# A change to a kernel

A Trainium2 kernel in raw Bass for eight cores. Each change is traced through the code before it is run; then its result is given, and at the end why.

## The inputs

From the reference program:

~~~python
D_MODEL = 2048
BATCH = 8
SEQ = 2048
DEPTH = 1
RET_HEADS = 4
RET_HEAD_DIM = 256
RET_WIDTH = RET_HEADS * RET_HEAD_DIM
RET_CHUNK = 128
RET_ROPE_THETA = 10000.0
MOBA_HEADS = 8
MOBA_HEAD_DIM = 128
MOBA_WIDTH = MOBA_HEADS * MOBA_HEAD_DIM
MOBA_BLOCK = 256
MOBA_TOPK = 3
MOBA_Q_CHUNK = 64
ROPE_THETA = 500000.0
ROT_DIM = MOBA_HEAD_DIM // 4
D_FF = 5632
CONV_WIDTH = 3
EPS = 1e-6
IN_SIZES = (RET_WIDTH, RET_WIDTH, RET_WIDTH, RET_WIDTH,
            MOBA_WIDTH, MOBA_WIDTH, MOBA_WIDTH,
            D_MODEL, D_MODEL)
IN_TOTAL = sum(IN_SIZES)
def setup_inputs(seed: int = 0) -> dict:
    key = jax.random.key(seed)
    ks = jax.random.split(key, 14)
    f32 = jnp.float32
    def normal(k, shape, scale):
        return jax.random.normal(k, shape, f32) * scale
    def gain(k, shape):
        return 1.0 + 0.05 * jax.random.normal(k, shape, f32)
    return {
        "x": jax.random.normal(ks[0], (BATCH, SEQ, D_MODEL), f32),
        "attn_norm_w": gain(ks[1], (DEPTH, D_MODEL)),
        "w_in": normal(ks[2], (DEPTH, D_MODEL, IN_TOTAL), D_MODEL ** -0.5),
        "ret_norm_w": gain(ks[3], (DEPTH, RET_WIDTH)),
        "w_ret_up": normal(ks[4], (DEPTH, RET_WIDTH, D_MODEL), RET_WIDTH ** -0.5),
        "w_moba_up": normal(ks[5], (DEPTH, MOBA_WIDTH, D_MODEL), MOBA_WIDTH ** -0.5),
        "w_out": normal(ks[6], (DEPTH, D_MODEL, D_MODEL), D_MODEL ** -0.5),
        "ffn_norm_w": gain(ks[7], (DEPTH, D_MODEL)),
        "w_ffn_up": normal(ks[8], (DEPTH, D_MODEL, 2 * D_FF), D_MODEL ** -0.5),
        "conv_w": normal(ks[9], (DEPTH, CONV_WIDTH, 2 * D_FF), CONV_WIDTH ** -0.5),
        "conv_b": normal(ks[10], (DEPTH, 2 * D_FF), 0.01),
        "w_ffn_down": normal(ks[11], (DEPTH, D_FF, D_MODEL), D_FF ** -0.5),
        "final_norm_w": gain(ks[12], (D_MODEL,)),
    }
~~~

## The kernel

This version passes the check below. Parts that the changes do not touch are left out, as marked.

~~~python
import math
from contextlib import ExitStack
import numpy as np
import ml_dtypes
import concourse.bass as bass
import concourse.mybir as mybir
from concourse.bass_utils import run_bass_kernel_spmd
F32 = mybir.dt.float32
BF16 = mybir.dt.bfloat16
AF = mybir.ActivationFunctionType
ALU = mybir.AluOpType
AX = mybir.AxisListType
S = 2048
D = 2048
NT = 16
KC = 16
DFF = 5632
NFF = 44
IN_TOTAL = 11264
OFF_RQ, OFF_RK, OFF_RV, OFF_RG, OFF_MQ, OFF_MK, OFF_MV, OFF_GR, OFF_GM = (
    0, 1024, 2048, 3072, 4096, 5120, 6144, 7168, 9216)
# ... lines 22 to 28 stand in the diff
        self.step = step
        self.n = 0
        self.counts = book.setdefault(name, {})
        self.final = book["final"]
    def mark(self, *event):
        self.n += self.step
        self.counts[event] = self.n
        return self.sem, self.step
    def also(self, *event):
        self.counts[event] = self.n
    def at(self, *event):
        return self.sem, (self.counts[event] if self.final else 1)
# ... lines 41 to 103 left out
def sb_size(shape, dtype):
    n = 4 if dtype is F32 else 2
    for d in shape[1:]:
        n *= d
    return (n + 63) // 64 * 64
def lay(nc, k, base, specs):
    for name, shape, dtype in specs:
        k.tile[name] = nc.alloc_sbuf_tensor_at(name, list(shape), dtype, offset=base)
        base += sb_size(shape, dtype)
    assert base <= 229344, base
    return base
def ring(name, n, shape, dtype):
    return [(f"{name}{i}", shape, dtype) for i in range(n)]
def place_tiles(nc, k):
# ... lines 118 to 134 left out
    lay(nc, k, h, [
        ("r_cos", [128, S], F32), ("r_sin", [128, S], F32), ("r_dt", [128, 4, 128], F32), ("r_zeta", [128, 4], F32),
        ("r_epsq", [128, 4, 512], F32), ("r_retw", [128, 8], F32), ("r_qT", [128, 2, S], BF16),
        ("r_kT", [128, 2, S], BF16), ("r_vT", [128, 2, S], BF16), ("r_kTok", [128, NT, 256], BF16),
# ... lines 139 to 157 stand in the diff
    k.psum_full = one("psum_full")
    k.act_out = one("act_out")
    k.dve_out = one("dve_out")
    k.w_in = [one(f"w_in{i}", 16) for i in range(NW)]
    k.const_in = one("const_in", 16)
    k.x_in = [one(f"x_in{i}", 16) for i in range(2)]
    k.swap_in = one("swap_in", 16)
    k.om_out = [one(f"om_out{i}", 16) for i in range(2)]
    k.or_out = one("or_out", 16)
# ... lines 167 to 183 stand in the diff
    for h in range(8):
        for what, off in (("mq", OFF_MQ), ("mk", OFF_MK), ("mv", OFF_MV)):
            plan.append(((what, h), d["w_in"], off + h * 128, KC))
    for h in range(4):
        for what, off in (("rq", OFF_RQ), ("rk", OFF_RK), ("rv", OFF_RV), ("rg", OFF_RG)):
# ... lines 189 to 198 left out
    k.w_plan = plan
    k.w_index = {key: i for i, (key, _, _, _) in enumerate(plan)}
def pe_weights(pe, k, *key):
    i = k.w_index[key]
    pe.wait_ge(*k.w_in[i % NW].at(*key))
    return k.tile[f"wring{i % NW}"]
def pe_norm(pe, k):
    ident = k.tile["ident"]
    pe.wait_ge(*k.const_in.at("base"))
    for t in range(NT):
        xn = k.tile[f"p_xn{t % 2}"]
        pe.wait_ge(*k.dve_out.at("p_xn", t))
        for half in range(2):
            bank = 2 * (t % 2) + half
            pv = k.ps[bank][:].bitcast(BF16)
            if t >= 2:
                pe.wait_ge(*k.act_out.at("p_hT", t - 2, half))
            for c8 in range(8):
                c = half * 8 + c8
                mm = pe.transpose(pv[:, c8 * 128:(c8 + 1) * 128], xn[:, c * 128:(c + 1) * 128], ident[:])
            mm.then_inc(*k.psum_full.mark("p_tr", t, half))
def pe_project(pe, k, wt, bank, j, acts, nk=KC):
    for kc in range(nk):
        mm = pe.matmul(k.ps[bank][:, :], wt[:, kc, :], acts[:, kc, j * 512:(j + 1) * 512],
                       start=(kc == 0), stop=(kc == nk - 1))
    return mm
def pe_moba_heads(pe, k, h):
    T, s = k.tile, h % 2
    for what in ("mq", "mk", "mv"):
        wt = pe_weights(pe, k, what, h)
# ... lines 229 to 243 left out
    for half in range(2):
        pv = k.ps[half][:].bitcast(BF16)
# ... lines 246 to 251 left out
    T, s = k.tile, h % 2
# ... lines 253 to 259 left out
        mm = pe.matmul(k.ps[2][:, t * 8:(t + 1) * 8], T[f"m_qT{s}"][:, t * 128:(t + 1) * 128], T[f"m_kmb{s}"][:, 0:8],
                       start=True, stop=True)
    mm.then_inc(*k.psum_full.mark("m_bscore", h))
def pe_moba_bias(pe, k, h):
    T = k.tile
# ... lines 265 to 276 left out
    T, s = k.tile, h % 2
    j, i = PAIRS[p]
    bank = 4 + p % 2
# ... lines 280 to 286 left out
    mm = pe.matmul(k.ps[bank][:, :], T["m_ind"][:, i // 2, :], T["m_biasT"][:, j * 512:(j + 1) * 512],
                   start=False, stop=not diag)
    if diag:
        mm = pe.matmul(k.ps[bank][:, :], T["ident"][:], T["m_cm"][:, i - 4 * j, :], start=False, stop=True)
    mm.then_inc(*k.psum_full.mark("m_S", h, p))
def pe_moba_att(pe, k, h):
    T, s = k.tile, h % 2
# ... lines 294 to 296 left out
    for p, (j, i) in enumerate(PAIRS):
# ... lines 298 to 303 left out
        E = T[f"m_E{p % 3}"]
        pe.matmul(k.ps[6][:, :], T[f"m_vtok{s}"][:, i, :], E[:], start=(i == 0), stop=last)
        mm = pe.matmul(k.ps[7][:, :], T["ones"][:], E[:], start=(i == 0), stop=last)
# ... lines 307 to 325 left out
        base = 2 * (j % 2)
# ... lines 327 to 337 left out
    T = k.tile
    for what, src in (("r_kTok", "r_kT"), ("r_vtok", "r_vT")):
# ... lines 340 to 354 left out
    T, st = k.tile, n % 2
    cs = slice(n * 128, (n + 1) * 128)
# ... lines 357 to 361 left out
        mm = pe.matmul(k.ps[st][:, 0:128], T["r_kT"][:, c, cs], T["r_qT"][:, c, cs], start=(c == 0), stop=(c == 1))
# ... lines 363 to 370 left out
def pe_ret_b(pe, k, h, n):
    T, st = k.tile, n % 2
    cs = slice(n * 128, (n + 1) * 128)
# ... lines 374 to 380 left out
    for ec in range(2):
        reg = k.ps[4 + st][:, ec * 128:(ec + 1) * 128]
        mm = pe.matmul(reg, T["r_vtok"][:, n, ec * 128:(ec + 1) * 128], T[f"r_PT{st}"][:], start=True, stop=(n == 0))
        if n > 0:
            for c in range(2):
                mm = pe.matmul(reg, T[f"r_Wb{st}"][:, c * 256 + ec * 128:c * 256 + (ec + 1) * 128], T["r_qT"][:, c, cs],
                               start=False, stop=(c == 1))
    mm.then_inc(*k.psum_full.mark("r_O", h, n))
def pe_ret(pe, k):
    T = k.tile
    pe.wait_ge(*k.act_out.at("end", "moba"))
    pe.wait_ge(*k.dve_out.at("end", "moba"))
    for h in range(4):
# ... lines 394 to 404 left out
        for j in range(4):
# ... lines 406 to 409 left out
            for c in range(2):
                mm = pe.matmul(k.ps[j][:, :], T["ones"][:], T["r_vT"][:, c, sl], start=(c == 0), stop=(c == 1))
            mm.then_inc(*k.psum_full.mark("r_ssq", h, j))
    k.psum_full.also("end", "ret")
def pe_merge(pe, k):
    T = k.tile
    pe.wait_ge(*k.act_out.at("end", "ret"))
    pe.wait_ge(*k.dve_out.at("end", "ret"))
    pe.wait_ge(*k.or_in.at("all"))
    pe.wait_ge(*k.om_in.at("all"))
    it = 0
    for c in range(KC):
        ws = [pe_weights(pe, k, what, c) for what in ("gr", "gm", "ru", "mu")]
        for j in range(4):
            base = 4 * (it % 2)
            if it >= 2:
                pe.wait_ge(*k.act_out.at("g_sg", it - 2))
                pe.wait_ge(*k.dve_out.at("g_tt", it - 2))
            pe_project(pe, k, ws[0], base, j, T["hT"])
            pe_project(pe, k, ws[1], base + 1, j, T["hT"]).then_inc(*k.psum_full.mark("g_gate", it))
            pe_project(pe, k, ws[2], base + 2, j, T["g_orA"], 8)
            pe_project(pe, k, ws[3], base + 3, j, T["g_omA"], 8).then_inc(*k.psum_full.mark("g_up", it))
            it += 1
# ... lines 433 to 494 stand in the diff
    pe_ret(pe, k)
    pe_merge(pe, k)
    pe_out(pe, k)
    pe_ffn_up(pe, k)
    pe_ffn_down(pe, k)
def act_rms(act, k, pre, t, xt, junk):
    ss, sd = k.tile[f"{pre}_ss"], k.tile[f"{pre}_sd"]
    act.activation(out=junk[:], in_=xt[:], func=AF.Square, accum_out=ss[:, t:t + 1]).then_inc(
        *k.act_out.mark(f"{pre}_ss", t))
    act.wait_ge(*k.act_out.at(f"{pre}_ss", t))
    act.activation(out=sd[:, t:t + 1], in_=ss[:, t:t + 1], func=AF.Sqrt, scale=1.0 / D,
                   bias=k.tile["epst"][:, 0:1]).then_inc(*k.act_out.mark(f"{pre}_sd", t))
def act_norm(act, k):
    T = k.tile
    act.wait_ge(*k.dve_out.at("eps"))
    for t in range(NT):
        act.wait_ge(*k.x_in[t % 2].at(t))
        act_rms(act, k, "p", t, T[f"p_xt{t % 2}"], T["p_junk"])
        for half in range(2):
            pv = k.ps[2 * (t % 2) + half][:].bitcast(BF16)
# ... lines 515 to 520 left out
    T, s = k.tile, h % 2
    for what, dst in (("mq", f"m_qT{s}"), ("mk", f"m_kT{s}")):
# ... lines 523 to 538 left out
    T = k.tile
# ... lines 540 to 564 left out
def act_ret(act, k):
    T = k.tile
# ... lines 567 to 571 left out
    for h in range(4):
        for what, dst, func in (("rv", "r_vT", AF.Copy), ("rg", "r_gs", AF.Silu)):
# ... lines 574 to 585 left out
        for n in range(NT):
# ... lines 587 to 591 left out
            act.activation(out=T["r_oraw"][:, :, n * 128:(n + 1) * 128],
                           in_=k.ps[4 + n % 2][:, 0:256].rearrange("p (c n) -> p c n", n=128), func=AF.Copy).then_inc(
# ... lines 594 to 600 left out
def act_merge(act, k):
    T = k.tile
    act.wait_ge(*k.psum_full.at("end", "ret"))
    act.wait_ge(*k.dve_out.at("end", "ret"))
    act.wait_ge(*k.or_out.at("all"))
    for it in range(4 * KC):
# ... lines 607 to 670 stand in the diff
    act_ret(act, k)
    act_merge(act, k)
    act_out_stage(act, k)
    act_ffn_up(act, k)
    act_final(act, k)
def dve_rstd(dve, k, pre, t, xt, wbc, out, *done):
    sd, rstd = k.tile[f"{pre}_sd"], k.tile[f"{pre}_rstd"]
    dve.wait_ge(*k.act_out.at(f"{pre}_sd", t))
    dve.reciprocal(rstd[:, t:t + 1], sd[:, t:t + 1]).then_inc(*k.dve_out.mark(f"{pre}_rstd", t))
    dve.wait_ge(*k.dve_out.at(f"{pre}_rstd", t))
    return dve.scalar_tensor_tensor(out=out[:], in0=xt[:], scalar=rstd[:, t:t + 1], in1=wbc[:], op0=ALU.mult,
                                    op1=ALU.mult)
def dve_norm(dve, k):
    T = k.tile
# ... lines 685 to 695 left out
    T, s = k.tile, h % 2
    rr, rp = T["m_rr"], T["m_rp"]
    for what, dst in (("mq", f"m_qT{s}"), ("mk", f"m_kT{s}")):
# ... lines 699 to 720 left out
    for half in range(2):
# ... lines 722 to 726 left out
    T = k.tile
# ... lines 728 to 754 left out
    T, s = k.tile, h % 2
# ... lines 756 to 767 left out
    T = k.tile
# ... lines 769 to 784 left out
    T = k.tile
# ... lines 786 to 804 left out
def dve_ret(dve, k):
    T = k.tile
# ... lines 807 to 812 left out
    for h in range(4):
# ... lines 814 to 847 left out
        for j in range(4):
# ... lines 849 to 857 left out
            for ec in range(2):
                ch = h * 2 + ec
                dve.scalar_tensor_tensor(out=T[f"r_tmp{ec}"][:], in0=T["r_oraw"][:, ec, sl],
                                         scalar=T["r_retw"][:, ch:ch + 1], in1=T["r_nrm"][:], op0=ALU.mult,
                                         op1=ALU.mult).then_inc(*k.dve_out.mark("r_normed", h, j, ec))
                dve.wait_ge(*k.dve_out.at("r_normed", h, j, ec))
                dve.tensor_tensor(out=T["r_kT"][:, ec, sl], in0=T[f"r_tmp{ec}"][:], in1=T["r_gs"][:, ec, sl],
                                  op=ALU.mult).then_inc(*k.dve_out.mark("r_or_half", h, j, ec))
            k.dve_out.also("r_or", h, j)
    k.dve_out.also("end", "ret")
def dve_merge(dve, k):
    T = k.tile
    dve.wait_ge(*k.psum_full.at("end", "ret"))
    dve.wait_ge(*k.act_out.at("end", "ret"))
    dve.wait_ge(*k.or_out.at("all"))
    for c in range(KC):
        mc = T[f"g_mgc{c % 2}"]
        for j in range(4):
            it = 4 * c + j
# ... lines 877 to 956 stand in the diff
    dve_ret(dve, k)
    dve_merge(dve, k)
# ... lines 959 to 965 stand in the diff
        if i >= NW:
            pool.wait_ge(*k.psum_full.at("used", *k.w_plan[i - NW][0]))
# ... lines 968 to 996 stand in the diff
def sp_norm(sp, k):
    d = k.dram
    sp_const(sp, k, (("ident", d["c_ident"]), ("ones", d["c_ones"]),
# ... lines 1000 to 1003 left out
        sp.dma_start(out=k.tile[f"p_xt{t % 2}"][:], in_=d["x"][t * 128:(t + 1) * 128, :]).then_inc(
            *k.x_in[t % 2].mark(t))
def sp_moba(sp, k):
    T, d = k.tile, k.dram
# ... lines 1008 to 1014 left out
        for what in ("mq", "mk"):
# ... lines 1016 to 1022 left out
        sp.dma_start(out=k.om[h * 128:(h + 1) * 128, :], in_=T[f"m_oout{h % 2}"][:]).then_inc(*k.om_out[h % 2].mark(h))
# ... lines 1024 to 1027 left out
    T, d = k.tile, k.dram
# ... lines 1029 to 1041 left out
def sp_merge(sp, k):
    T = k.tile
    sp.wait_ge(*k.psum_full.at("end", "ret"))
    sp.wait_ge(*k.act_out.at("end", "ret"))
    sp.wait_ge(*k.dve_out.at("end", "ret"))
    sp.wait_ge(*k.or_out.at("all"))
# ... lines 1048 to 1137 stand in the diff
    sp_ret(sp, k)
    sp_merge(sp, k)
# ... lines 1140 to 1146 stand in the diff
    k = Kern()
    k.dram = {}
    def din(name, shape, dt=F32):
        k.dram[name] = nc.dram_tensor(name, list(shape), dt, kind="ExternalInput").ap()
# ... lines 1151 to 1166 left out
    k.dram["out"] = nc.dram_tensor("out", [S, D], F32, kind="ExternalOutput").ap()
    def scratch(name, shape, dt):
        return nc.dram_tensor(name, list(shape), dt, kind="Internal").ap()
    k.om = scratch("scr_om", [1024, S], BF16)
    k.oret = scratch("scr_or", [1024, S], BF16)
# ... lines 1172 to 1178 stand in the diff
        place_tiles(nc, k)
        place_signals(nc, k, stack, book)
        pe_program(nc.tensor, k)
        act_program(nc.scalar, k)
# ... lines 1183 to 1210 left out
def kernel(**inputs):
# ... lines 1212 to 1215 left out
    for b in range(8):
        mm = dict(shared)
# ... lines 1218 to 1221 left out
~~~

## The check

Each version is built for the chip and then run in the instruction-level simulator with its race detector on. The run must end, and the outputs must be finite and agree with the reference within bounds. A version can fail by a data race, a semaphore race, a deadlock, NaN or inf, wrong values, a read of memory that it has not written, or a refusal by the build. The simulator fills memory that was never written with NaN and refuses most reads of bytes that still belong to an earlier tile.

## Change 1, to the kernel above

~~~diff
--- before.py
+++ after.py
@@ -22,7 +22,7 @@
 EPS = 1e-6
 NEG = -30000.0
 SCALE = 128.0 ** -0.5
-NW = 8
+NW = 6
 class Signal:
     def __init__(self, nc, stack, book, name, step=1):
         self.sem = stack.enter_context(nc.semaphore(name))
@@ -139,19 +139,27 @@
         ("r_vtok", [128, NT, 256], BF16), ("r_gs", [128, 2, S], BF16), ("r_oraw", [128, 2, S], F32)]
         + ring("r_tmp", 4, [128, 512], F32) + [("r_W", [128, 512], F32)] + ring("r_Wb", 2, [128, 512], BF16)
         + ring("r_PT", 2, [128, 128], BF16) + [("r_nrm", [128, 512], F32)])
-    lay(nc, k, h, [("g_orA", [128, 8, S], BF16), ("g_omA", [128, 8, S], BF16)] + ring("g_sg", 4, [128, 512], F32)
-        + ring("g_tt", 4, [128, 512], F32) + ring("g_mgc", 2, [128, S], BF16))
-    h2 = lay(nc, k, a, [("h2T", [128, KC, S], BF16)])
-    lay(nc, k, h2, [("o_wout", [128, KC, D], BF16), ("o_wbc", [128, D], F32)] + ring("o_mgt", 2, [128, KC * 128], BF16)
-        + ring("o_xb", 2, [128, D], F32) + [("o_xn", [128, D], BF16), ("o_ss", [128, NT], F32),
-                                            ("o_sd", [128, NT], F32), ("o_rstd", [128, NT], F32)])
-    lay(nc, k, h2, [("f_convw", [128, 3 * 88], F32), ("f_convb", [128, 88], F32)]
-        + ring("f_ua", 2, [128, S + 2], F32) + ring("f_ub", 2, [128, S + 2], F32) + ring("f_ya", 2, [128, S], F32)
-        + ring("f_yb", 2, [128, S], F32) + ring("f_g", 2, [128, S], BF16))
-    lay(nc, k, a, ring("d_wd", 2, [128, NFF, 512], BF16) + ring("d_gtt", 3, [128, NFF * 128], BF16)
-        + ring("d_x2q", 3, [128, 512], F32) + ring("d_x3q", 2, [128, 512], F32))
-    lay(nc, k, a, [("e_wbc", [128, D], F32)] + ring("e_x3t", 2, [128, D], F32) + ring("e_ot", 2, [128, D], F32) + [
-        ("e_junk", [128, D], BF16), ("e_ss", [128, NT], F32), ("e_sd", [128, NT], F32), ("e_rstd", [128, NT], F32)])
+    b = lay(nc, k, h, [("g_orA", [128, 8, S], BF16), ("g_omA", [128, 8, S], BF16)])
+    g = lay(nc, k, b, ring("g_sg", 4, [128, 512], F32))
+    w = lay(nc, k, g, ring("g_mgc", 2, [128, S], BF16))
+    m = lay(nc, k, w, [("o_wout0", [128, KC, 512], BF16), ("o_wout1", [128, KC, 512], BF16)])
+    lay(nc, k, m, [("o_mgt0", [128, 14 * 128], BF16), ("o_mgt1", [128, 14 * 128], BF16)])
+    lay(nc, k, a, [("h2T", [128, KC, S], BF16)])
+    lay(nc, k, h, [("o_wout2", [128, KC, 512], BF16), ("o_wout3", [128, KC, 512], BF16)]
+        + ring("o_xb", 3, [128, D], F32) + [("o_wbc", [128, D], F32)])
+    lay(nc, k, b, [("o_xn", [128, D], BF16), ("o_mgt2", [128, 14 * 128], BF16), ("o_ss", [128, NT], F32),
+                   ("o_sd", [128, NT], F32), ("o_rstd", [128, NT], F32)])
+    f = lay(nc, k, h, [("f_ua", [128, S + 2], F32), ("f_ub", [128, S + 2], F32)] + ring("f_ya", 3, [128, 512], F32)
+            + ring("f_yb", 3, [128, 512], F32) + [("f_convw", [128, 3 * 88], F32), ("f_convb", [128, 88], F32)])
+    f = lay(nc, k, f, ring("f_g", 2, [128, S], BF16) + ring("d_gtt", 3, [128, NFF * 128], BF16))
+    top = 229344 - sb_size([128, NFF, 512], BF16)
+    lay(nc, k, f, ring("d_xq", 2, [128, 512], F32))
+    lay(nc, k, top, [("d_wd0", [128, NFF, 512], BF16)])
+    x = lay(nc, k, a, [("d_wd1", [128, NFF, 512], BF16), ("d_wd2", [128, NFF, 512], BF16)])
+    lay(nc, k, x, [("d_xq2", [128, 512], F32), ("d_xq3", [128, 512], F32)])
+    lay(nc, k, a, ring("e_xr", 3, [128, D], F32) + [
+        ("e_wbc", [128, D], F32), ("e_junk", [128, D], BF16), ("e_ss", [128, NT], F32), ("e_sd", [128, NT], F32),
+        ("e_rstd", [128, NT], F32)])
 def place_signals(nc, k, stack, book):
     def one(name, step=1):
         return Signal(nc, stack, book, name, step)
@@ -167,17 +175,17 @@
     k.or_in = one("or_in", 16)
     k.om_in = one("om_in", 16)
     k.mg_out = [one(f"mg_out{i}", 16) for i in range(2)]
-    k.wout_in = one("wout_in", 16)
-    k.mgt_in = [one(f"mgt_in{i}", 16) for i in range(2)]
-    k.xb_in = [one(f"xb_in{i}", 16) for i in range(2)]
-    k.x2_out = [one(f"x2_out{i}", 16) for i in range(2)]
+    k.wout_in = [one(f"wout_in{i}", 16) for i in range(4)]
+    k.mgt_in = [one(f"mgt_in{i}", 16) for i in range(3)]
+    k.xb_in = [one(f"xb_in{i}", 16) for i in range(3)]
+    k.x2_out = [one(f"x2_out{i}", 16) for i in range(3)]
     k.gt_out = [one(f"gt_out{i}", 16) for i in range(2)]
-    k.wd_in = [one(f"wd_in{i}", 16) for i in range(2)]
+    k.wd_in = [one(f"wd_in{i}", 16) for i in range(3)]
     k.gtt_in = [one(f"gtt_in{i}", 16) for i in range(3)]
-    k.x2q_in = [one(f"x2q_in{i}", 16) for i in range(3)]
-    k.x3_out = [one(f"x3_out{i}", 16) for i in range(2)]
-    k.x3_in = [one(f"x3_in{i}", 16) for i in range(2)]
-    k.y_out = [one(f"y_out{i}", 16) for i in range(2)]
+    k.xq_in = [one(f"xq_in{i}", 16) for i in range(4)]
+    k.x3_out = [one(f"x3_out{i}", 16) for i in range(4)]
+    k.xr_in = [one(f"xr_in{i}", 16) for i in range(3)]
+    k.y_out = [one(f"y_out{i}", 16) for i in range(3)]
 def weight_plan(k):
     d = k.dram
     plan = []
@@ -433,62 +441,96 @@
         for what in ("gr", "gm", "ru", "mu"):
             k.psum_full.also("used", what, c)
     k.psum_full.also("end", "merge")
+OUT_ORDER = [(t, cg) for cg in range(4) for t in range(3)] + [(t, cg) for t in range(3, NT) for cg in range(4)]
+OUT_PLACE = {tc: n for n, tc in enumerate(OUT_ORDER)}
+def pe_out_tr(pe, k, t):
+    T = k.tile
+    pe.wait_ge(*k.dve_out.at("o_xn", t))
+    for half in range(2):
+        bank = 4 + 2 * (t % 2) + half
+        pv = k.ps[bank][:].bitcast(BF16)
+        if t >= 2:
+            pe.wait_ge(*k.act_out.at("o_h2T", t - 2, half))
+        for c8 in range(8):
+            c = half * 8 + c8
+            mm = pe.transpose(pv[:, c8 * 128:(c8 + 1) * 128], T["o_xn"][:, c * 128:(c + 1) * 128], T["ident"][:])
+        mm.then_inc(*k.psum_full.mark("o_tr", t, half))
 def pe_out(pe, k):
     T = k.tile
     pe.wait_ge(*k.act_out.at("end", "merge"))
-    pe.wait_ge(*k.dve_out.at("end", "merge"))
-    pe.wait_ge(*k.wout_in.at("all"))
-    for t in range(NT):
-        s = t % 2
-        pe.wait_ge(*k.mgt_in[s].at(t))
-        for cg in range(4):
-            if t >= 1:
-                pe.wait_ge(*k.dve_out.at("o_x2", t - 1, cg))
-            for kc in range(KC):
-                mm = pe.matmul(k.ps[cg][:, :], T[f"o_mgt{s}"][:, kc * 128:(kc + 1) * 128],
-                               T["o_wout"][:, kc, cg * 512:(cg + 1) * 512], start=(kc == 0), stop=(kc == KC - 1))
-            mm.then_inc(*k.psum_full.mark("o_mm", t, cg))
-        pe.wait_ge(*k.dve_out.at("o_xn", t))
-        for half in range(2):
-            bank = 4 + 2 * s + half
-            pv = k.ps[bank][:].bitcast(BF16)
-            if t >= 2:
-                pe.wait_ge(*k.act_out.at("o_h2T", t - 2, half))
-            for c8 in range(8):
-                c = half * 8 + c8
-                mm = pe.transpose(pv[:, c8 * 128:(c8 + 1) * 128], T["o_xn"][:, c * 128:(c + 1) * 128], T["ident"][:])
-            mm.then_inc(*k.psum_full.mark("o_tr", t, half))
+    for n, (t, cg) in enumerate(OUT_ORDER):
+        bank = n % 4
+        if n < 4:
+            pe.wait_ge(*k.dve_out.at("g_tt", 4 * KC - 2))
+        else:
+            pe.wait_ge(*k.dve_out.at("o_x2", *OUT_ORDER[n - 4]))
+        pe.wait_ge(*k.wout_in[cg].at("all"))
+        pe.wait_ge(*k.mgt_in[t % 3].at(t))
+        if n == 0:
+            pe.wait_ge(*k.dve_out.at("g_mg", 4 * (KC - 1) - 1))
+        for kc in range(KC):
+            if kc < 14:
+                lhsT = T[f"o_mgt{t % 3}"][:, kc * 128:(kc + 1) * 128]
+            else:
+                lhsT = T[f"g_mgc{kc % 2}"][:, t * 128:(t + 1) * 128]
+            if n == 0 and kc == 15:
+                pe.wait_ge(*k.dve_out.at("end", "merge"))
+            mm = pe.matmul(k.ps[bank][:, :], lhsT, T[f"o_wout{cg}"][:, kc, :], start=(kc == 0), stop=(kc == KC - 1))
+        mm.then_inc(*k.psum_full.mark("o_mm", t, cg))
+        if (t, cg) == (2, 3):
+            pe_out_tr(pe, k, 0)
+        elif t == 3 and cg == 1:
+            pe_out_tr(pe, k, 1)
+        elif t == 3 and cg == 3:
+            pe_out_tr(pe, k, 2)
+        elif t >= 4 and cg == 2:
+            pe_out_tr(pe, k, t - 1)
     k.psum_full.also("end", "out")
 def pe_ffn_up(pe, k):
     T = k.tile
-    pe.wait_ge(*k.act_out.at("end", "out"))
-    pe.wait_ge(*k.dve_out.at("end", "out"))
-    g = 0
     for c in range(NFF):
-        for what in ("fa", "fb"):
-            wt = pe_weights(pe, k, what, c)
-            for j in range(4):
+        wa, wb = pe_weights(pe, k, "fa", c), pe_weights(pe, k, "fb", c)
+        for j in range(4):
+            for ab, wt in enumerate((wa, wb)):
+                g = 8 * c + 2 * j + ab
+                if c == 0 and ab == 0 and j < 3:
+                    pe.wait_ge(*k.act_out.at("o_h2T", 4 * j + 3, 1))
                 if g >= 8:
                     pe.wait_ge(*k.act_out.at("f_y", g - 8))
+                elif g < 4:
+                    pe.wait_ge(*k.dve_out.at("o_x2", *OUT_ORDER[60 + g]))
+                else:
+                    pe.wait_ge(*k.act_out.at("o_h2T", 14 + (g - 4) // 2, g % 2))
                 pe_project(pe, k, wt, g % 8, j, T["h2T"]).then_inc(*k.psum_full.mark("f_up", g))
-                g += 1
-            k.psum_full.also("used", what, c)
+            if c == 0 and j == 0:
+                pe_out_tr(pe, k, NT - 1)
+        k.psum_full.also("used", "fa", c)
+        k.psum_full.also("used", "fb", c)
     k.psum_full.also("end", "ffn_up")
-SEQ7 = [(q, t) for q in range(4) for t in range(NT)]
+SEQ7 = [(q, t) for q in range(2) for t in range(NT)] + [(q, t) for t in range(NT) for q in (2, 3)]
+WD_OF = (0, 1, 2, 0)
+def gtt_load(n):
+    return n if n < 2 * NT else 2 * NT + (n - 2 * NT) // 2
 def pe_ffn_down(pe, k):
     T = k.tile
-    pe.wait_ge(*k.act_out.at("end", "ffn_up"))
     for n, (q, t) in enumerate(SEQ7):
+        g = gtt_load(n)
         if t == 0:
-            pe.wait_ge(*k.wd_in[q % 2].at(q))
-        pe.wait_ge(*k.gtt_in[n % 3].at(n))
-        if n >= 8:
+            pe.wait_ge(*k.wd_in[WD_OF[q]].at(q))
+        pe.wait_ge(*k.gtt_in[g % 3].at(g))
+        if n < 8:
+            pe.wait_ge(*k.act_out.at("f_y", 8 * NFF - 8 + n))
+        else:
             pe.wait_ge(*k.dve_out.at("d_x3", n - 8))
         for kc in range(NFF):
-            mm = pe.matmul(k.ps[n % 8][:, :], T[f"d_gtt{n % 3}"][:, kc * 128:(kc + 1) * 128], T[f"d_wd{q % 2}"][:, kc, :],
-                           start=(kc == 0), stop=(kc == NFF - 1))
+            if g < 3 and kc >= NFF - 2:
+                if n == 0:
+                    pe.wait_ge(*k.dve_out.at("f_g", kc, 3))
+                lhsT = T[f"f_g{kc % 2}"][:, t * 128:(t + 1) * 128]
+            else:
+                lhsT = T[f"d_gtt{g % 3}"][:, kc * 128:(kc + 1) * 128]
+            mm = pe.matmul(k.ps[n % 8][:, :], lhsT, T[f"d_wd{WD_OF[q]}"][:, kc, :], start=(kc == 0), stop=(kc == NFF - 1))
         mm.then_inc(*k.psum_full.mark("d_mm", n))
-    k.psum_full.also("end", "ffn_down")
 def pe_program(pe, k):
     pe_norm(pe, k)
     pe_moba(pe, k)
@@ -607,64 +649,67 @@
         base, k2 = 4 * (it % 2), 2 * (it % 2)
         act.wait_ge(*k.psum_full.at("g_gate", it))
         if it >= 2:
-            act.wait_ge(*k.dve_out.at("g_tt", it - 2))
+            act.wait_ge(*k.dve_out.at("g_mg", it - 2))
         for i in range(2):
             a = act.activation(out=T[f"g_sg{k2 + i}"][:], in_=k.ps[base + i][:, :], func=AF.Sigmoid)
         a.then_inc(*k.act_out.mark("g_sg", it))
     k.act_out.also("end", "merge")
+def act_out_tr(act, k, t):
+    for half in range(2):
+        act.wait_ge(*k.psum_full.at("o_tr", t, half))
+        act.activation(out=k.tile["h2T"][:, half * 8:(half + 1) * 8, t * 128:(t + 1) * 128],
+                       in_=k.ps[4 + 2 * (t % 2) + half][:].bitcast(BF16).rearrange("p (c n) -> p c n", n=128),
+                       func=AF.Copy).then_inc(*k.act_out.mark("o_h2T", t, half))
 def act_out_stage(act, k):
     T = k.tile
     act.wait_ge(*k.psum_full.at("end", "merge"))
     act.wait_ge(*k.dve_out.at("end", "merge"))
-    act.wait_ge(*k.mg_out[0].at("all"))
-    act.wait_ge(*k.mg_out[1].at("all"))
     for t in range(NT):
-        s = t % 2
-        for cg in range(4):
-            act.wait_ge(*k.dve_out.at("o_x2", t, cg))
+        act.wait_ge(*k.dve_out.at("o_x2", t, 3))
         if t >= 1:
             act.wait_ge(*k.psum_full.at("o_tr", t - 1, 1))
-        act_rms(act, k, "o", t, T[f"o_xb{s}"], T["o_xn"])
-        for half in range(2):
-            act.wait_ge(*k.psum_full.at("o_tr", t, half))
-            act.activation(out=T["h2T"][:, half * 8:(half + 1) * 8, t * 128:(t + 1) * 128],
-                           in_=k.ps[4 + 2 * s + half][:].bitcast(BF16).rearrange("p (c n) -> p c n", n=128),
-                           func=AF.Copy).then_inc(*k.act_out.mark("o_h2T", t, half))
-    k.act_out.also("end", "out")
+        act_rms(act, k, "o", t, T[f"o_xb{t % 3}"], T["o_xn"])
+        if t < NT - 1:
+            act_out_tr(act, k, t)
 def act_ffn_up(act, k):
     T = k.tile
     act.wait_ge(*k.psum_full.at("end", "out"))
-    act.wait_ge(*k.dve_out.at("end", "out"))
-    act.wait_ge(*k.x2_out[0].at("all"))
-    act.wait_ge(*k.x2_out[1].at("all"))
     act.wait_ge(*k.const_in.at("ffn"))
-    g = 0
     for c in range(NFF):
-        s = c % 2
-        for ab in range(2):
-            chn = ab * NFF + c
-            u, y = T[f"f_u{'ab'[ab]}{s}"], T[f"f_y{'ab'[ab]}{s}"]
-            if c >= 2:
-                act.wait_ge(*k.dve_out.at("f_tap", c - 2, ab, 0))
-                act.wait_ge(*k.dve_out.at("f_g", c - 2))
-            for j in range(4):
+        for j in range(4):
+            n = 4 * c + j
+            for ab in range(2):
+                g = 8 * c + 2 * j + ab
+                chn = ab * NFF + c
+                u, y = T["f_u" + "ab"[ab]], T[f"f_y{'ab'[ab]}{n % 3}"]
                 act.wait_ge(*k.psum_full.at("f_up", g))
+                if c >= 1:
+                    act.wait_ge(*k.dve_out.at("f_tap", c - 1, min(j + 1, 3), ab, 0))
+                elif j == 0:
+                    act.wait_ge(*k.dve_out.at("f_halo"))
                 act.activation(out=u[:, 2 + j * 512:2 + (j + 1) * 512], in_=k.ps[g % 8][:, :], func=AF.Copy).then_inc(
                     *k.act_out.mark("f_u", g))
-                act.activation(out=y[:, j * 512:(j + 1) * 512], in_=k.ps[g % 8][:, :], func=AF.Identity,
+                if n >= 3:
+                    act.wait_ge(*k.dve_out.at("f_g", (n - 3) // 4, (n - 3) % 4))
+                act.activation(out=y[:], in_=k.ps[g % 8][:, :], func=AF.Identity,
                                scale=T["f_convw"][:, 2 * 88 + chn:2 * 88 + chn + 1],
                                bias=T["f_convb"][:, chn:chn + 1]).then_inc(*k.act_out.mark("f_y", g))
-                g += 1
-        act.wait_ge(*k.dve_out.at("f_tap", c, 0, 0))
-        act.activation(out=T[f"f_ya{s}"][:], in_=T[f"f_ya{s}"][:], func=AF.Silu).then_inc(*k.act_out.mark("f_silu", c))
+            if n == 0:
+                act_out_tr(act, k, NT - 1)
+            else:
+                act_silu(act, k, n - 1)
+    act_silu(act, k, 4 * NFF - 1)
     k.act_out.also("end", "ffn_up")
+def act_silu(act, k, n):
+    y = k.tile[f"f_ya{n % 3}"]
+    act.wait_ge(*k.dve_out.at("f_tap", n // 4, n % 4, 0, 0))
+    act.activation(out=y[:], in_=y[:], func=AF.Silu).then_inc(*k.act_out.mark("f_silu", n // 4, n % 4))
 def act_final(act, k):
     T = k.tile
-    act.wait_ge(*k.psum_full.at("end", "ffn_down"))
-    act.wait_ge(*k.dve_out.at("end", "ffn_down"))
+    act.wait_ge(*k.psum_full.at("d_mm", 2 * NT - 1))
     for t in range(NT):
-        act.wait_ge(*k.x3_in[t % 2].at(t))
-        act_rms(act, k, "e", t, T[f"e_x3t{t % 2}"], T["e_junk"])
+        act.wait_ge(*k.dve_out.at("d_x3", 2 * NT + 2 * t + 1))
+        act_rms(act, k, "e", t, T[f"e_xr{t % 3}"], T["e_junk"])
 def act_program(act, k):
     act_norm(act, k)
     act_moba(act, k)
@@ -877,80 +922,86 @@
             base, k2 = 4 * (it % 2), 2 * (it % 2)
             dve.wait_ge(*k.psum_full.at("g_up", it))
             dve.wait_ge(*k.act_out.at("g_sg", it))
-            if it >= 2:
-                dve.wait_ge(*k.dve_out.at("g_mg", it - 2))
             for i in range(2):
-                a = dve.tensor_tensor(out=T[f"g_tt{k2 + i}"][:], in0=k.ps[base + 2 + i][:, :], in1=T[f"g_sg{k2 + i}"][:],
-                                      op=ALU.mult)
+                sg = T[f"g_sg{k2 + i}"]
+                a = dve.tensor_tensor(out=sg[:], in0=k.ps[base + 2 + i][:, :], in1=sg[:], op=ALU.mult)
             a.then_inc(*k.dve_out.mark("g_tt", it))
             dve.wait_ge(*k.dve_out.at("g_tt", it))
             if c >= 2 and j == 0:
                 dve.wait_ge(*k.mg_out[c % 2].at(c - 2))
-            dve.tensor_tensor(out=mc[:, j * 512:(j + 1) * 512], in0=T[f"g_tt{k2}"][:], in1=T[f"g_tt{k2 + 1}"][:],
+            dve.tensor_tensor(out=mc[:, j * 512:(j + 1) * 512], in0=T[f"g_sg{k2}"][:], in1=T[f"g_sg{k2 + 1}"][:],
                               op=ALU.add).then_inc(*k.dve_out.mark("g_mg", it))
     k.dve_out.also("end", "merge")
 def dve_out_stage(dve, k):
     T = k.tile
-    dve.wait_ge(*k.const_in.at("out"))
-    for t in range(NT):
-        s = t % 2
-        xb = T[f"o_xb{s}"]
-        dve.wait_ge(*k.xb_in[s].at(t))
-        for cg in range(4):
-            dve.wait_ge(*k.psum_full.at("o_mm", t, cg))
-            dve.tensor_tensor(out=xb[:, cg * 512:(cg + 1) * 512], in0=k.ps[cg][:, :], in1=xb[:, cg * 512:(cg + 1) * 512],
-                              op=ALU.add).then_inc(*k.dve_out.mark("o_x2", t, cg))
-        dve.wait_ge(*k.dve_out.at("o_x2", t, 3))
-        dve_rstd(dve, k, "o", t, xb, T["o_wbc"], T["o_xn"]).then_inc(*k.dve_out.mark("o_xn", t))
-    k.dve_out.also("end", "out")
+    for n, (t, cg) in enumerate(OUT_ORDER):
+        xb = T[f"o_xb{t % 3}"]
+        cs = slice(cg * 512, (cg + 1) * 512)
+        dve.wait_ge(*k.xb_in[t % 3].at(t))
+        dve.wait_ge(*k.psum_full.at("o_mm", t, cg))
+        dve.tensor_tensor(out=xb[:, cs], in0=k.ps[n % 4][:, :], in1=xb[:, cs], op=ALU.add).then_inc(
+            *k.dve_out.mark("o_x2", t, cg))
+        normed = {(2, 3): [0, 1], (3, 1): [2]}.get((t, cg), [t] if t >= 3 and cg == 3 else [])
+        for done in normed:
+            if done == 0:
+                dve.wait_ge(*k.const_in.at("out"))
+            dve_rstd(dve, k, "o", done, T[f"o_xb{done % 3}"], T["o_wbc"], T["o_xn"]).then_inc(
+                *k.dve_out.mark("o_xn", done))
 def dve_ffn_up(dve, k):
     T = k.tile
-    dve.wait_ge(*k.act_out.at("end", "out"))
-    dve.wait_ge(*k.x2_out[0].at("all"))
-    dve.wait_ge(*k.x2_out[1].at("all"))
+    dve.wait_ge(*k.psum_full.at("end", "out"))
     dve.wait_ge(*k.const_in.at("ffn"))
     for ab in "ab":
-        for s in range(2):
-            dve.memset(T[f"f_u{ab}{s}"][:, 0:2], 0.0).then_inc(*k.dve_out.mark("f_halo", ab, s))
-    dve.wait_ge(*k.dve_out.at("f_halo", "b", 1))
+        dve.memset(T["f_u" + ab][:, 0:2], 0.0).then_inc(*k.dve_out.mark("f_halo_" + ab))
+    k.dve_out.also("f_halo")
+    dve.wait_ge(*k.dve_out.at("f_halo"))
+    for s in range(3):
+        dve.wait_ge(*k.x2_out[s].at("all"))
     for c in range(NFF):
-        s = c % 2
-        for ab in range(2):
-            chn = ab * NFF + c
-            u, y = T[f"f_u{'ab'[ab]}{s}"], T[f"f_y{'ab'[ab]}{s}"]
-            dve.wait_ge(*k.act_out.at("f_y", 8 * c + 4 * ab + 3))
-            for tap in (1, 0):
-                off = tap
-                if tap == 0:
-                    dve.wait_ge(*k.dve_out.at("f_tap", c, ab, 1))
-                dve.scalar_tensor_tensor(out=y[:], in0=u[:, off:off + S], scalar=T["f_convw"][:, tap * 88 + chn:tap * 88 + chn + 1],
-                                         in1=y[:], op0=ALU.mult, op1=ALU.add).then_inc(
-                    *k.dve_out.mark("f_tap", c, ab, tap))
-        dve.wait_ge(*k.act_out.at("f_silu", c))
-        dve.wait_ge(*k.dve_out.at("f_tap", c, 1, 0))
-        if c >= 2:
-            dve.wait_ge(*k.gt_out[s].at(c - 2))
-        dve.tensor_tensor(out=T[f"f_g{s}"][:], in0=T[f"f_ya{s}"][:], in1=T[f"f_yb{s}"][:], op=ALU.mult).then_inc(
-            *k.dve_out.mark("f_g", c))
+        for j in range(4):
+            n = 4 * c + j
+            for ab in range(2):
+                chn = ab * NFF + c
+                u, y = T["f_u" + "ab"[ab]], T[f"f_y{'ab'[ab]}{n % 3}"]
+                dve.wait_ge(*k.act_out.at("f_y", 8 * c + 2 * j + ab))
+                for tap in (1, 0):
+                    if tap == 0:
+                        dve.wait_ge(*k.dve_out.at("f_tap", c, j, ab, 1))
+                    dve.scalar_tensor_tensor(out=y[:], in0=u[:, j * 512 + tap:j * 512 + tap + 512],
+                                             scalar=T["f_convw"][:, tap * 88 + chn:tap * 88 + chn + 1], in1=y[:],
+                                             op0=ALU.mult, op1=ALU.add).then_inc(
+                        *k.dve_out.mark("f_tap", c, j, ab, tap))
+            if n >= 1:
+                dve_gate(dve, k, n - 1)
+    dve_gate(dve, k, 4 * NFF - 1)
     k.dve_out.also("end", "ffn_up")
+def dve_gate(dve, k, n):
+    T, c, j = k.tile, n // 4, n % 4
+    dve.wait_ge(*k.act_out.at("f_silu", c, j))
+    dve.wait_ge(*k.dve_out.at("f_tap", c, j, 1, 0))
+    if c >= 2 and j == 0:
+        dve.wait_ge(*k.gt_out[c % 2].at(c - 2))
+    dve.tensor_tensor(out=T[f"f_g{c % 2}"][:, j * 512:(j + 1) * 512], in0=T[f"f_ya{n % 3}"][:], in1=T[f"f_yb{n % 3}"][:],
+                      op=ALU.mult).then_inc(*k.dve_out.mark("f_g", c, j))
 def dve_ffn_down(dve, k):
     T = k.tile
-    for n in range(len(SEQ7)):
+    for n, (q, t) in enumerate(SEQ7):
         dve.wait_ge(*k.psum_full.at("d_mm", n))
-        dve.wait_ge(*k.x2q_in[n % 3].at(n))
-        if n >= 2:
-            dve.wait_ge(*k.x3_out[n % 2].at(n - 2))
-        dve.tensor_tensor(out=T[f"d_x3q{n % 2}"][:], in0=k.ps[n % 8][:, :], in1=T[f"d_x2q{n % 3}"][:],
-                          op=ALU.add).then_inc(*k.dve_out.mark("d_x3", n))
-    k.dve_out.also("end", "ffn_down")
-def dve_final(dve, k):
-    T = k.tile
-    dve.wait_ge(*k.const_in.at("final"))
-    for t in range(NT):
-        s = t % 2
-        if t >= 2:
-            dve.wait_ge(*k.y_out[s].at(t - 2))
-        dve_rstd(dve, k, "e", t, T[f"e_x3t{s}"], T["e_wbc"], T[f"e_ot{s}"]).then_inc(*k.dve_out.mark("e_ot", t))
+        if q < 2:
+            xq = T[f"d_xq{n % 4}"]
+            dve.wait_ge(*k.xq_in[n % 4].at(n))
+            dve.tensor_tensor(out=xq[:], in0=k.ps[n % 8][:, :], in1=xq[:], op=ALU.add).then_inc(
+                *k.dve_out.mark("d_x3", n))
+            continue
+        xr = T[f"e_xr{t % 3}"]
+        cs = slice(q * 512, (q + 1) * 512)
+        dve.wait_ge(*k.xr_in[t % 3].at(t))
+        dve.tensor_tensor(out=xr[:, cs], in0=k.ps[n % 8][:, :], in1=xr[:, cs], op=ALU.add).then_inc(
+            *k.dve_out.mark("d_x3", n))
+        if q == 3:
+            if t == 0:
+                dve.wait_ge(*k.const_in.at("final"))
+            dve_rstd(dve, k, "e", t, xr, T["e_wbc"], xr).then_inc(*k.dve_out.mark("e_y", t))
 def dve_program(dve, k):
     dve_norm(dve, k)
     dve_moba(dve, k)
@@ -959,7 +1010,6 @@
     dve_out_stage(dve, k)
     dve_ffn_up(dve, k)
     dve_ffn_down(dve, k)
-    dve_final(dve, k)
 def pool_ring(pool, k, lo, hi):
     for i in range(lo, hi):
         key, src, col0, nk = k.w_plan[i]
@@ -968,29 +1018,50 @@
         pool.dma_start(out=k.tile[f"wring{i % NW}"][:, 0:nk, :],
                        in_=src[0:nk * 128, col0:col0 + 128].rearrange("(kc p) n -> p kc n", p=128)).then_inc(
             *k.w_in[i % NW].mark(*key))
+def pool_wout(pool, k, cg):
+    for kq in range(4):
+        pool.dma_start(out=k.tile[f"o_wout{cg}"][:, kq * 4:(kq + 1) * 4, :],
+                       in_=k.dram["w_out"][kq * 512:(kq + 1) * 512, cg * 512:(cg + 1) * 512].rearrange(
+                           "(kc p) n -> p kc n", p=128)).then_inc(*k.wout_in[cg].mark("all"))
+def pool_wd(pool, k, q, lo, hi):
+    for kc in range(lo, hi):
+        pool.dma_start(out=k.tile[f"d_wd{WD_OF[q]}"][:, kc, :],
+                       in_=k.dram["w_ffn_down"][kc * 128:(kc + 1) * 128, q * 512:(q + 1) * 512]).then_inc(
+            *k.wd_in[WD_OF[q]].mark(q))
 def pool_program(pool, k):
-    T, d = k.tile, k.dram
-    n_attn = 8 * 3 + 4 * 8 + KC * 4
-    pool_ring(pool, k, 0, n_attn)
+    first_merge = 8 * 3 + 4 * 8
+    n_attn = first_merge + KC * 4
+    pool_ring(pool, k, 0, first_merge + 16)
+    pool.wait_ge(*k.psum_full.at("end", "ret"))
+    pool.wait_ge(*k.act_out.at("end", "ret"))
+    pool.wait_ge(*k.dve_out.at("end", "ret"))
+    pool_wout(pool, k, 0)
+    pool_ring(pool, k, first_merge + 16, first_merge + 24)
+    pool_wout(pool, k, 1)
+    pool_ring(pool, k, first_merge + 24, n_attn)
     pool.wait_ge(*k.psum_full.at("end", "merge"))
-    pool.wait_ge(*k.dve_out.at("end", "merge"))
-    pool.wait_ge(*k.mg_out[0].at("all"))
-    pool.wait_ge(*k.mg_out[1].at("all"))
-    for kc in range(KC):
-        pool.dma_start(out=T["o_wout"][:, kc, :], in_=d["w_out"][kc * 128:(kc + 1) * 128, :],
-                       max_dma_last_dim=4096).then_inc(*k.wout_in.mark("all"))
-    pool_ring(pool, k, n_attn, len(k.w_plan))
+    pool_wout(pool, k, 2)
+    pool_wout(pool, k, 3)
+    pool_ring(pool, k, n_attn, n_attn + NW)
+    pool.wait_ge(*k.psum_full.at("end", "out"))
+    for c in range(NFF):
+        if 2 * c + 2 + NW <= 2 * NFF:
+            pool_ring(pool, k, n_attn + NW + 2 * c, n_attn + NW + 2 * c + 2)
+        else:
+            pool.wait_ge(*k.psum_full.at("used", "fb", c - 3))
+        pool_wd(pool, k, 0, c, c + 1)
     pool.wait_ge(*k.psum_full.at("end", "ffn_up"))
-    pool.wait_ge(*k.dve_out.at("end", "ffn_up"))
-    pool.wait_ge(*k.gt_out[0].at("all"))
-    pool.wait_ge(*k.gt_out[1].at("all"))
-    for q in range(4):
-        if q >= 2:
-            pool.wait_ge(*k.psum_full.at("d_mm", (q - 1) * NT - 1))
-        for kc in range(NFF):
-            pool.dma_start(out=T[f"d_wd{q % 2}"][:, kc, :],
-                           in_=d["w_ffn_down"][kc * 128:(kc + 1) * 128, q * 512:(q + 1) * 512]).then_inc(
-                *k.wd_in[q % 2].mark(q))
+    for n in range(16):
+        if n == 8:
+            pool.wait_ge(*k.act_out.at("end", "ffn_up"))
+            pool.wait_ge(*k.dve_out.at("end", "ffn_up"))
+        if n >= 1:
+            pool.wait_ge(*k.psum_full.at("d_mm", n - 1))
+        q, part = 1 + n // 8, n % 8
+        pool_wd(pool, k, q, NFF * part // 8, NFF * (part + 1) // 8)
+    for n in range(16):
+        pool.wait_ge(*k.psum_full.at("d_mm", NT - 1 + n // 2))
+        pool_wd(pool, k, 3, NFF * n // 16, NFF * (n + 1) // 16)
 def sp_const(sp, k, pairs, event):
     for tile, src in pairs:
         sp.dma_start(out=k.tile[tile][:], in_=src).then_inc(*k.const_in.mark(event))
@@ -1048,90 +1119,108 @@
     for c in range(8):
         sp.dma_start(out=T["g_orA"][:, c, :], in_=k.oret[c * 128:(c + 1) * 128, :]).then_inc(*k.or_in.mark("all"))
         sp.dma_start(out=T["g_omA"][:, c, :], in_=k.om[c * 128:(c + 1) * 128, :]).then_inc(*k.om_in.mark("all"))
-    for c in range(KC):
+    for c in range(KC - 2):
         sp.wait_ge(*k.dve_out.at("g_mg", 4 * c + 3))
         sp.dma_start(out=k.mg[:, :, c * 128:(c + 1) * 128].rearrange("t p n -> p t n"),
                      in_=T[f"g_mgc{c % 2}"][:, :].rearrange("p (t n) -> p t n", n=128)).then_inc(*k.mg_out[c % 2].mark(c))
-        k.mg_out[c % 2].also("all")
+    sp.wait_ge(*k.mg_out[0].at(KC - 4))
+    sp.wait_ge(*k.mg_out[1].at(KC - 3))
 def sp_out(sp, k):
     T, d = k.tile, k.dram
+    def load_mg(t):
+        if t >= 3:
+            sp.wait_ge(*k.psum_full.at("o_mm", t - 3, 3))
+        sp.dma_start(out=T[f"o_mgt{t % 3}"][:], in_=k.mg[t][:, 0:14 * 128]).then_inc(*k.mgt_in[t % 3].mark(t))
+    def load_x(t):
+        if t >= 3:
+            sp.wait_ge(*k.dve_out.at("o_xn", t - 3))
+            sp.wait_ge(*k.x2_out[t % 3].at(t - 3))
+        sp.dma_start(out=T[f"o_xb{t % 3}"][:], in_=d["x"][t * 128:(t + 1) * 128, :]).then_inc(*k.xb_in[t % 3].mark(t))
+    load_mg(0)
+    load_mg(1)
     sp.wait_ge(*k.psum_full.at("end", "merge"))
+    load_x(0)
+    load_x(1)
+    load_x(2)
+    sp.wait_ge(*k.act_out.at("end", "merge"))
     sp.wait_ge(*k.dve_out.at("end", "merge"))
-    sp.wait_ge(*k.mg_out[0].at("all"))
-    sp.wait_ge(*k.mg_out[1].at("all"))
+    load_mg(2)
     sp_const(sp, k, (("o_wbc", d["ffn_norm_w"].partition_broadcast(128)),), "out")
-    def loads(t):
-        s = t % 2
-        if t >= 2:
-            sp.wait_ge(*k.psum_full.at("o_mm", t - 2, 3))
-        sp.dma_start(out=T[f"o_mgt{s}"][:], in_=k.mg[t]).then_inc(*k.mgt_in[s].mark(t))
-        if t >= 2:
-            sp.wait_ge(*k.dve_out.at("o_xn", t - 2))
-            sp.wait_ge(*k.x2_out[s].at(t - 2))
-        sp.dma_start(out=T[f"o_xb{s}"][:], in_=d["x"][t * 128:(t + 1) * 128, :]).then_inc(*k.xb_in[s].mark(t))
-    loads(0)
     for t in range(NT):
-        if t + 1 < NT:
-            loads(t + 1)
         sp.wait_ge(*k.dve_out.at("o_x2", t, 3))
-        sp.dma_start(out=k.x2[t * 128:(t + 1) * 128, :], in_=T[f"o_xb{t % 2}"][:]).then_inc(*k.x2_out[t % 2].mark(t))
-        k.x2_out[t % 2].also("all")
+        sp.dma_start(out=k.x2[t * 128:(t + 1) * 128, :], in_=T[f"o_xb{t % 3}"][:]).then_inc(*k.x2_out[t % 3].mark(t))
+        k.x2_out[t % 3].also("all")
+        if t + 3 < NT:
+            load_mg(t + 3)
+            load_x(t + 3)
 def sp_ffn_up(sp, k):
     T, d = k.tile, k.dram
     sp.wait_ge(*k.psum_full.at("end", "out"))
-    sp.wait_ge(*k.act_out.at("end", "out"))
-    sp.wait_ge(*k.x2_out[0].at("all"))
-    sp.wait_ge(*k.x2_out[1].at("all"))
     sp_const(sp, k, (("f_convw", d["convw_t"]), ("f_convb", d["convb_t"])), "ffn")
     for c in range(NFF):
-        sp.wait_ge(*k.dve_out.at("f_g", c))
+        if c == NFF - 2:
+            for t in range(3):
+                sp.wait_ge(*k.gt_out[0].at(NFF - 4))
+                sp.wait_ge(*k.gt_out[1].at(NFF - 3))
+                sp.dma_start(out=T[f"d_gtt{t}"][:, 0:(NFF - 2) * 128], in_=k.gt[t][:, 0:(NFF - 2) * 128]).then_inc(
+                    *k.gtt_in[t].mark(t))
+        sp.wait_ge(*k.dve_out.at("f_g", c, 3))
         sp.dma_start(out=k.gt[:, :, c * 128:(c + 1) * 128].rearrange("t p n -> p t n"),
                      in_=T[f"f_g{c % 2}"][:, :].rearrange("p (t n) -> p t n", n=128)).then_inc(*k.gt_out[c % 2].mark(c))
         k.gt_out[c % 2].also("all")
 def sp_ffn_down(sp, k):
-    T = k.tile
+    T, d = k.tile, k.dram
     sp.wait_ge(*k.psum_full.at("end", "ffn_up"))
+    sp.wait_ge(*k.act_out.at("end", "ffn_up"))
     sp.wait_ge(*k.dve_out.at("end", "ffn_up"))
     sp.wait_ge(*k.gt_out[0].at("all"))
     sp.wait_ge(*k.gt_out[1].at("all"))
-    def loads(n):
+    def load_gt(g):
+        t = g % NT
+        done = g - 3 if g - 3 < 2 * NT else 2 * NT + 2 * (g - 3 - 2 * NT) + 1
+        sp.wait_ge(*k.psum_full.at("d_mm", done))
+        sp.dma_start(out=T[f"d_gtt{g % 3}"][:], in_=k.gt[t]).then_inc(*k.gtt_in[g % 3].mark(g))
+    def load_xq(n):
         q, t = SEQ7[n]
-        s = n % 3
-        if n >= 3:
-            sp.wait_ge(*k.psum_full.at("d_mm", n - 3))
-            sp.wait_ge(*k.dve_out.at("d_x3", n - 3))
-        sp.dma_start(out=T[f"d_gtt{s}"][:], in_=k.gt[t]).then_inc(*k.gtt_in[s].mark(n))
-        sp.dma_start(out=T[f"d_x2q{s}"][:], in_=k.x2[t * 128:(t + 1) * 128, q * 512:(q + 1) * 512]).then_inc(
-            *k.x2q_in[s].mark(n))
-    loads(0)
-    loads(1)
-    for n, (q, t) in enumerate(SEQ7):
-        if n + 2 < len(SEQ7):
-            loads(n + 2)
+        if n >= 4:
+            sp.wait_ge(*k.x3_out[n % 4].at(n - 4))
+        sp.dma_start(out=T[f"d_xq{n % 4}"][:], in_=k.x2[t * 128:(t + 1) * 128, q * 512:(q + 1) * 512]).then_inc(
+            *k.xq_in[n % 4].mark(n))
+    def load_xr(t):
+        if t >= 3:
+            sp.wait_ge(*k.y_out[t % 3].at(t - 3))
+        xr = T[f"e_xr{t % 3}"]
+        sp.dma_start(out=xr[:, 0:1024], in_=k.x3[t * 128:(t + 1) * 128, :]).then_inc(*k.xr_in[t % 3].mark(t))
+        sp.dma_start(out=xr[:, 1024:2048], in_=k.x2[t * 128:(t + 1) * 128, 1024:2048]).then_inc(*k.xr_in[t % 3].mark(t))
+    load_xq(0)
+    load_xq(1)
+    for n in range(2 * NT):
+        q, t = SEQ7[n]
+        if n >= 1 and n + 2 < 2 * NT + 2:
+            load_gt(n + 2)
+        if n + 2 < 2 * NT:
+            load_xq(n + 2)
         sp.wait_ge(*k.dve_out.at("d_x3", n))
-        sp.dma_start(out=k.x3[t * 128:(t + 1) * 128, q * 512:(q + 1) * 512], in_=T[f"d_x3q{n % 2}"][:]).then_inc(
-            *k.x3_out[n % 2].mark(n))
-        k.x3_out[n % 2].also("all")
-def sp_final(sp, k):
-    T, d = k.tile, k.dram
-    sp.wait_ge(*k.psum_full.at("end", "ffn_down"))
-    sp.wait_ge(*k.dve_out.at("end", "ffn_down"))
-    sp.wait_ge(*k.x3_out[0].at("all"))
-    sp.wait_ge(*k.x3_out[1].at("all"))
+        sp.dma_start(out=k.x3[t * 128:(t + 1) * 128, q * 512:(q + 1) * 512], in_=T[f"d_xq{n % 4}"][:]).then_inc(
+            *k.x3_out[n % 4].mark(n))
+        k.x3_out[n % 4].also("all")
+    sp.wait_ge(*k.psum_full.at("d_mm", 2 * NT - 1))
     sp_const(sp, k, (("e_wbc", d["final_norm_w"].partition_broadcast(128)),), "final")
-    def load(t):
-        if t >= 2:
-            sp.wait_ge(*k.dve_out.at("e_ot", t - 2))
-        sp.dma_start(out=T[f"e_x3t{t % 2}"][:], in_=k.x3[t * 128:(t + 1) * 128, :]).then_inc(*k.x3_in[t % 2].mark(t))
-    load(0)
+    for s in range(4):
+        sp.wait_ge(*k.x3_out[s].at("all"))
+    load_xr(0)
+    load_xr(1)
+    load_xr(2)
     for t in range(NT):
-        if t + 1 < NT:
-            load(t + 1)
-        sp.wait_ge(*k.dve_out.at("e_ot", t))
-        sp.dma_start(out=d["out"][t * 128:(t + 1) * 128, :], in_=T[f"e_ot{t % 2}"][:]).then_inc(*k.y_out[t % 2].mark(t))
-        k.y_out[t % 2].also("all")
-    sp.wait_ge(*k.y_out[0].at("all"))
-    sp.wait_ge(*k.y_out[1].at("all"))
+        if t + 2 < NT:
+            load_gt(2 * NT + t + 2)
+        sp.wait_ge(*k.dve_out.at("e_y", t))
+        sp.dma_start(out=d["out"][t * 128:(t + 1) * 128, :], in_=T[f"e_xr{t % 3}"][:]).then_inc(*k.y_out[t % 3].mark(t))
+        k.y_out[t % 3].also("all")
+        if t + 3 < NT:
+            load_xr(t + 3)
+    for s in range(3):
+        sp.wait_ge(*k.y_out[s].at("all"))
 def sp_program(sp, k):
     sp_norm(sp, k)
     sp_moba(sp, k)
@@ -1140,7 +1229,6 @@
     sp_out(sp, k)
     sp_ffn_up(sp, k)
     sp_ffn_down(sp, k)
-    sp_final(sp, k)
 def build_nc(book):
     consts, _ = _get_consts()
     nc = bass.Bass("TRN2", target_bir_lowering=False)
@@ -1172,7 +1260,7 @@
     k.mg = scratch("scr_mg", [NT, 128, KC * 128], BF16)
     k.x2 = scratch("scr_x2", [S, D], F32)
     k.gt = scratch("scr_gt", [NT, 128, NFF * 128], BF16)
-    k.x3 = scratch("scr_x3", [S, D], F32)
+    k.x3 = scratch("scr_x3", [S, 1024], F32)
     weight_plan(k)
     with ExitStack() as stack:
         k.ps = [stack.enter_context(nc.psum_tensor(f"ps{i}", [128, 512], F32)) for i in range(8)]
~~~

### Trace

1. The diff, in order.
- `NW` 8 to 6: the weight ring and `w_in`.
- Layout: `g_tt` removed; `o_wout` split in four; three `o_xb` and `o_mgt`; new `f_*`, `d_*`, `e_*` places.
- Signals: four `wout_in`, three `wd_in`, four `xq_in`, three `xr_in`.
- PE: `OUT_ORDER`, transposes interleaved with output matmuls, an FFN entry without the `end out` barriers, a split `SEQ7`.
- ACT: `g_sg` guarded by `g_mg`, the last `h2T` transpose moved into `act_ffn_up`, chunked FFN.
- DVE: products in place in `g_sg`, chunked taps and gates, final norm in place.
- Pool: weights prefetched. SP: early loads, `x3` 1024 wide.

2. Layout overlaps, by offset from `h`. `g_sg` is 65536..73728, `g_mgc` 73728..81920, `o_wout0/1` 81920..114688, `o_mgt0/1` to 121856. The value of `h` stands in omitted lines, so no total can be formed. Does the early `o_wout0` load hit retention tiles? It overlays `r_oraw` and `r_tmp`; `pool_wout(pool, k, 0)` follows waits for `"end", "ret"` from PE, ACT and DVE, which closes the engine uses. `o_wout2/3` and `o_xb` overlay `g_orA/g_omA`; both loads follow PE's `end merge`, and only PE reads those tiles. `o_xn`, `o_mgt2` and the statistics total 7872 bytes, inside the 8192 of `g_sg`.

3. Merge. For `it=2` ACT overwrites `g_sg0/1` after `g_mg(0)`, the last DVE reader. DVE waits for `g_tt(it)` before adding. At `c=14` and `15`, `g_mgc0` and `g_mgc1` are written after `mg_out` 12 and 13. These two columns are not stored; `pe_out` reads them through `g_mgc{kc % 2}`, having waited for `g_mg(59)` and, at `kc == 15`, for `end merge`. The loads of `o_mgt` take 14 columns after both `mg_out` waits. Consistent.

4. Output stage banks. `n=0..3` use banks 0..3, whose last merge user is `it=62`; ACT's `end merge` and `g_tt(62)` close that. Transposes use banks 4..7 after `o_xn`, issued after all DVE merge work.
Is there a cycle? After `(2,3)`, PE waits for `o_xn(0)`. DVE gets it from ACT's `o_sd(0)`, which needs only `o_x2(0,3)`. `o_xn(1)` needs `o_tr(0,1)`, which PE has by then issued. `o_xn(2)` comes after `(3,1)`, and its `o_tr(1,1)` follows PE's same point. For `t=4`, `tr(3)` after `(4,2)` needs `o_xn(3)`, made after `(3,3)`. SP's `load_x(3)` needs `o_xn(0)` and the `x2` store. The chain advances.

5. The FFN entry. The removed block held `act_out.at("end", "out")`, which covered every `h2T` write. In its place, for `c=0`:
`if c == 0 and ab == 0 and j < 3: pe.wait_ge(*k.act_out.at("o_h2T", 4 * j + 3, 1))`
and, for `g` in 4..7,
`pe.wait_ge(*k.act_out.at("o_h2T", 14 + (g - 4) // 2, g % 2))`.
Trips: `g=0` waits for token tile 3, half 1, and for `OUT_ORDER[60]` on bank 0. `g=2` waits for tile 7, half 1. `g=4` waits for tile 11 half 1 and tile 14 half 0; `g=5` for tile 14 half 1. These cover their 512 tokens.

6. Does `j=3` wait for enough? There `g=6`, `ab=0`: the first condition is false, and the second gives `("o_h2T", 15, 0)`. The call is `pe_project(..., T["h2T"])`, whose loop reads `acts[:, kc, 1536:2048]` for `kc` 0..15. Tile 15 is columns 1920..2047. ACT writes them in `act_out_tr`: half 0 fills `kc` 0..7, half 1 fills `kc` 8..15, with a separate increment each. The wait's value is the count at half 0. So `kc` 8..15 of `g=6` read bytes that half 1 writes, and the wait for `(15, 1)` stands only before `g=7`.

7. Could another path order them? PE executes `pe_out_tr(pe, k, NT - 1)` before `j=1`, which only produces `o_tr(15, *)`. `pe_weights` waits for DMAs. No PE wait between `g=5` and `g=7` reaches a count past `("o_h2T", 15, 0)`; ACT's half 1 is the instruction after that count. PE's eight matmuls for `kc` 0..7 give time, not order: the Trainium skill's overview page says engines run in parallel and synchronise only through semaphores. The suspicion stands: an ACT write and a PE read of the same SBUF bytes are unordered.

8. The rest of the FFN. `f_u` is single: at `c>=1` chunk `j` waits for `f_tap(c-1, min(j+1,3))`, which covers the two halo columns read by the next chunk. `f_y` is reused after `f_g(n-3)`. `f_g0` overlays `o_xb0`; DVE waits for all `x2_out`, and its first gate follows `f_silu(0,0)`, itself after ACT's transpose 15, which depends on `o_xn(15)`. Closed. The ring: the last trip `c=40` loads up to `n_attn + 88`, all weights.

9. Down stage. The first three `d_gtt` loads take 42 columns; PE takes 42 and 43 from `f_g`, waiting at `n == 0`. `d_wd1` covers only `h2T`, after PE's `end ffn_up`; `d_wd2` reaches `f_*` after ACT's and DVE's ends. `e_xr` and `e_wbc` lie within `d_wd1`, loaded after `d_mm(31)`. `gtt_load` gives 32 to 47 for paired columns, matching SP's loads. In `dve_rstd`, `e_sd` is behind `d_x3`, so the in-place norm is ordered.

10. Weighing. The printed waits give no deadlock. Data may happen to arrive in time at `g=6`, so values might come out right, but the missing order is present on every schedule. The forecast is a data race on `h2T`, tile 15, second half, between ACT's copy and PE's first FFN pass; the remaining doubt is whether the detector judges by order or by timing.

Verdict before the run: it fails with a data race (chance of passing: 10 in 100).

### Result

The version failed with a data race.

~~~text
RaceCondition: Single-core race (core 0)
READ(h2T_127) without proper synchronization with prior op WRITE(h2T_127) which is Activation instruction #940, but this READ is only synchronized with Activation instructions through #939.
Prior Instruction I-24084 : ACT Activation out=[dt.bfloat16@h2T_127_set+18304:[[32768, 128], [2048, 8], [1, 128]]] in=[dt.bfloat16@ps7_set:[[1024, 128], [1, 1024]], 0, 1, 0] func=ActivationFunctionType.Copy  update:S[act_out]++1
Current Instruction I-12976 :  PE Matmult out=[dt.float32@ps6_set:[[512, 128], [1, 512]]] in=[dt.bfloat16@h2T_127_set+17920:[[32768, 128], [1, 512]], dt.bfloat16@wring0_46_set+1024:[[2048, 128], [1, 128]]] start_tensor_calc=False stop_tensor_calc=False tile_size=(128, 128) tile_position=(0, 0) 
~~~

## Trying a fix

Step 6 found this. The read at h2T+17920 is 8*2048+1536, `kc` 8 of `g=6` into ps6; the write at +18304 is tile 15, half 1, Activation #940. PE's wait counts only half 0, #939. A repair can supply `("o_h2T", 15, 1)` before `g=6`.

~~~diff
--- before.py
+++ after.py
@@ -494,5 +494,5 @@
             for ab, wt in enumerate((wa, wb)):
                 g = 8 * c + 2 * j + ab
-                if c == 0 and ab == 0 and j < 3:
+                if c == 0 and ab == 0:
                     pe.wait_ge(*k.act_out.at("o_h2T", 4 * j + 3, 1))
                 if g >= 8:
~~~

With `j < 3` gone, `j=3` waits for `("o_h2T", 15, 1)` before `g=6`, so every `h2T` write precedes its first read. ACT reaches that copy after `f_up` 0 and 1 and `o_tr(15, *)`, all issued by PE before `g=2`, so no cycle arises. Counts and space stay unchanged. The remaining risk is a later race that this stop hid, in the FFN or down stage, where the value of `h` is not printed; a recount of those waits found none. Chance of passing: 88 in 100.

The patched version passed the check.

The run confirms that the wait for `("o_h2T", 15, 1)` before `g=6` orders the read and uncovers no second fault; the patched version was not run on a chip. The patch cures the fault. It gives up the overlap of the `kc` 0..7 matmuls of `g=6` with ACT's half 1. A wait for that count before `kc` 8, inside `pe_project`, would keep it. The later wait for `(15, 0)` now adds nothing.

## Why change 1 failed

The deciding rule, from the Trainium skill's overview page, is that engines run in parallel and are ordered only by semaphores. Before the change, `pe.wait_ge(*k.act_out.at("end", "out"))` stood ahead of every FFN matmul and counted both halves of each tile. A chip could read stale `h2T` in the failing version and harm the result (not run).

The trace in hindsight. Steps 6 and 7 decided it: the first found the half that the wait leaves out, the second closed the other possible paths.

The result settles step 10's doubt about the detector: it reports the missing order itself. Step 2's total was left open because `h` stands in omitted lines; step 9's claim about `d_wd2` reaching `f_*` rests on the same unseen offset. The trace named no second fault, and the patched version's run reported none.

To carry over. When a stage-wide barrier is replaced by per-bank or per-half waits, list for each matmul every chunk it reads and check that the last write of those chunks is ordered before it, by a wait just ahead of it, by an earlier wait of the same engine, or through a chain of waits over other engines. Here a wait chosen to free a PSUM bank did not cover the operand in `h2T`.
